# A change to a kernel

A Trainium2 kernel in raw Bass. Each change is traced through the code before it is run; then its result is given, and at the end why.

## The inputs

From the reference program:

~~~python
D_MODEL = 1024
BATCH = 1
SEQ = 512
DEPTH = 2
HEAD_DIM = 64
MLA_HEADS = 6
MLA_NOPE = 64
MLA_ROPE = 32
MLA_V = 64
MLA_QK = MLA_NOPE + MLA_ROPE
Q_LORA = 256
KV_LORA = 128
SWA_HEADS = 6
SWA_KV_HEADS = 2
SWA_GROUP = SWA_HEADS // SWA_KV_HEADS
WINDOW = 128
SB_HEADS = 4
BLOCK = 128
NUM_BUCKETS = 32
MAX_DISTANCE = 128
D_FF = 2816
ROPE_THETA = 10000.0
EPS = 1e-6
MLA_WIDTH = MLA_HEADS * MLA_V
SWA_WIDTH = SWA_HEADS * HEAD_DIM
SB_WIDTH = SB_HEADS * HEAD_DIM
D_MIX = MLA_WIDTH + SWA_WIDTH + SB_WIDTH
IN_SIZES = (Q_LORA, KV_LORA, MLA_ROPE,
            SWA_HEADS * HEAD_DIM, SWA_KV_HEADS * HEAD_DIM, SWA_KV_HEADS * HEAD_DIM,
            3 * SB_HEADS * HEAD_DIM)
D_IN = Q_LORA + KV_LORA + MLA_ROPE + (SWA_HEADS + 2 * SWA_KV_HEADS) * HEAD_DIM + 3 * SB_HEADS * HEAD_DIM
GRID_W = 64
CTX_LEN = 256
D_MIX_2 = D_MODEL
ATT_W = D_MIX_2 // 2
N_HEADS = ATT_W // HEAD_DIM
N_KV_HEADS = 2
GQA_GROUP = N_HEADS // N_KV_HEADS
KV_W = N_KV_HEADS * HEAD_DIM
CONV_K = 31
def setup_inputs(seed=0):
    out = dict(first_inputs(seed))
    for name, value in second_inputs(seed + 1).items():
        if name != "x":
            out[name + "_2"] = value
    return out
def setup_inputs(seed=0):
    import zlib
    import numpy as np
    out = dict(_drawn_inputs(seed))
    spreads = {}
    factors = {'q_a_norm': 5.783,
     'mla_q_norm': 6.277,
     'mla_k_norm': 6.503,
     'swa_q_norm': 5.161,
     'swa_k_norm': 5.638,
     'sinks': 8.0,
     'ctx_2': 4.221,
     'b_ada_2': 5.412,
     'norm_g_2': 8.0,
     'attn_sink_2': 8.0,
     'conv_b_2': 8.0,
     'conv_ln_g_2': 8.0,
     'conv_ln_b_2': 8.0,
     'b_four_2': 8.0,
     'final_g_2': 2.735}
    for name, (base, spread) in spreads.items():
        noise = np.random.default_rng([zlib.crc32(name.encode()), seed]).standard_normal(out[name].shape)
        drawn = base * np.exp(spread * noise) if base else spread * noise
        out[name] = __import__('jax').numpy.asarray(drawn.astype(out[name].dtype))
    for name, factor in factors.items():
        out[name] = (out[name] * factor).astype(out[name].dtype)
    return out
~~~

## The kernel

This version passes the check below. Parts that the changes do not touch are left out, as marked.

~~~python
import numpy as np
import concourse.bass as bass
import concourse.mybir as mybir
from concourse.alu_op_type import AluOpType as ALU
ACT = mybir.ActivationFunctionType
F32 = mybir.dt.float32
F32R = mybir.dt.float32r
I32 = mybir.dt.int32
AX = mybir.AxisListType.X
P = 128
D = 1024
KC = D // P
S = 512
NB = S // P
DEPTH = 2
EPS = 1e-6
D_FF = 2816
FC = D_FF // P
HD = 64
QL, KVL, ROPE = 256, 128, 32
QK = 96
# ... lines 22 to 25 left out
CTX = 256
NCB = CTX // P
B2_H, B2_G = 8, 4
CONV_K = 31
NEG = -1e30
MOD_W, MOD_ADA = 2 * 72, 2 * 24
FIRST_W, FIRST_ADA = 26, 4
FIRST_PE_W = 6
UP_W1 = 4
UP_W2, UP_ADA2 = 2, 2
LAYER_W = (UP_W1 + UP_W2) * (FC // 2)
# ... lines 37 to 51 left out
V2 = dict(ng=0, cw=8, cb=70, lg=72, lb=74, fb=76)
# ... lines 53 to 68 left out
class Queue:
    def __init__(self, prog, eng, name):
        self.prog, self.eng, self.done, self.seen = prog, eng, Counter(prog.nc, name), {}
        self.holder = prog.nc.alloc_semaphore(name + "_hold") if name == "sp_done" else None
    def need(self, *marks):
        for m in marks:
            if m is None:
                continue
            if isinstance(m, (list, tuple)):
                self.need(*m)
                continue
            c = m.counter
            old = self.seen.get(c)
            if old and old[1] == m.coef and old[0] >= m.const:
                continue
            if m.coef == 0 and m.const <= 0:
                continue
            self.seen[c] = (m.const, m.coef)
            self.eng.wait_ge(c.sem, m.const if m.coef == 0 else self.prog.reg * m.coef + m.const)
            if m.coef and self.holder:
                self.eng.sem_inc(self.holder, 1)
    def run(self, ins):
        ins.then_inc(self.done.sem, 1)
        self.done.const += 1
        return self.prog.mark(self.done)
    def load(self, counter, dst, src):
        self.eng.dma_start(dst, src).then_inc(counter.sem, 16)
# ... lines 96 to 100 left out
        self.pe = Queue(self, nc.tensor, "pe_done")
# ... lines 102 to 154 left out
def skewed(items, stages):
    for t in range(len(items) + len(stages) - 1):
        for s, stage in enumerate(stages):
            if 0 <= t - s < len(items):
                stage(items[t - s], t - s)
def build(nc, A, out):
    g = Prog(nc)
    pe, act, dve, sp = g.pe, g.act, g.dve, g.sp
    PE, SC, VE, GP = nc.tensor, nc.scalar, nc.vector, nc.gpsimd
    def exp_ln_tables():
        SC.preload_act_table_set("natural_log_exp_and_others")
    def silu_tables():
        SC.preload_act_table_set("silu_and_others")
# ... lines 168 to 170 left out
    def carve(base, size, items):
        made, off = [], 0
        for name, shape, dt in items:
            made.append(nc.alloc_sbuf_tensor_at(name, list(shape), dt, offset=base + off))
            off += (int(np.prod(shape[1:])) * 4 + 31) // 32 * 32
        assert off <= size, (items[0][0], off, size)
        return made
# ... lines 178 to 180 left out
    mods = sb("mods", [P, FIRST_W + DEPTH * LAYER_W])
# ... lines 182 to 184 left out
    vec2 = [sb(f"vec2_{l}", [P, V2_N]) for l in range(DEPTH)]
# ... lines 186 to 189 left out
    mod = [sb(f"mod{i}", [P, 24]) for i in range(4)]
    gain = [sb(f"gain{i}", [P, KC]) for i in range(4)]
# ... lines 192 to 194 left out
    sq = [sb(f"sq{i}", [P, S]) for i in range(2)]
    tmp = [sb(f"tmp{i}", [P, S]) for i in range(2)]
    rstd = [sb(f"rstd{i}", [P, S]) for i in range(2)]
    base = (nc.sbuf_base if isinstance(nc.sbuf_base, int) else nc.sbuf_base())
    base = (base + 63) // 64 * 64
    KB = 1024
    r_xs, r_stage, r_ring, r_misc = base, base + 32 * KB, base + 40 * KB, base + 72 * KB
    r_arena = base + 88 * KB
    T5_AT = 44 * KB
    arena_size = nc.sbuf_top - r_arena if isinstance(nc.sbuf_top, int) else nc.sbuf_usable_end - r_arena
    xh, xl = carve(r_xs, 32 * KB, [("xh", [P, KC, S], F32R), ("xl", [P, KC, S], F32R)])
    (stage,) = carve(r_stage, 8 * KB, [("stage", [P, 2, D], F32)])
    wh, wl = carve(r_ring, 32 * KB, [("wh", [P, 4, D], F32R), ("wl", [P, 4, D], F32R)])
    ah, al, mstage = carve(r_misc, 16 * KB, [("ah", [P, 2, S], F32R), ("al", [P, 2, S], F32R),
                                             ("mstage", [P, 2, D], F32)])
    (hid,) = carve(r_arena, arena_size, [("hid", [P, FC, S], F32)])
    (wuq, wukv, cq, kpe, _, va, qs, ks, vt, qc, kc, bias) = carve(r_arena, arena_size, [
# ... lines 212 to 214 left out
        ("bias", [P, NB, SWA_H, P], F32)])
    (otok,) = carve(r_arena, 16 * KB, [("otok", [P, NB, D], F32)])
    t5n, t5clamp, t5step, t5sum, posrow, relT, relD, poscol, poscolf = carve(r_arena + T5_AT, arena_size - T5_AT, [
        ("t5n", [P, NB, P], F32), ("t5_clamp", [P, S], F32), ("t5_step", [P, S], F32),
        ("t5_sum", [P, SWA_H, S], F32), ("t5_posrow", [P, S], I32), ("t5_table", [P, N_BUCKETS * SWA_H], F32),
        ("t5_delta", [P, N_BUCKETS * SWA_H], F32), ("t5_poscol", [P, NB], I32), ("t5_poscolf", [P, NB], F32)])
    FIRST_SLOTS = 8
    mfirst, afirst = carve(r_arena, T5_AT, [("mfirst", [P, FIRST_SLOTS, D], F32),
                                            ("afirst", [P, FIRST_W - FIRST_PE_W, P], F32)])
    qf, kf, pr = carve(r_xs, 32 * KB, [("qf", [P, MLA_H, S], F32), ("kf", [P, MLA_H, S], F32),
# ... lines 225 to 242 stand in the diff
    pr2, pt2, otc = carve(r_xs, 32 * KB, [("pr2", [P, 3, 640], F32), ("pt2", [P, 2, 640], F32),
                                          ("otc", [P, NCB, 512], F32)])
    ps = [nc.alloc_psum_tensor(f"ps{i}", [P, 512], F32) for i in range(8)]
    free = [None] * 8
    def C(name, n=P, p0=0, p1=P):
        return cst[p0:p1, CST[name]:CST[name] + n]
# ... lines 249 to 252 left out
    units = dict(n=0, stage_free=[None, None], ring_free=[None] * 4)
    def prep(src):
# ... lines 255 to 258 left out
        landed = sp.load(stage_in[s], stage[:, s, :], src)
# ... lines 260 to 266 left out
    def product(dst, r, xhs, xls, n=KC, chunks=None):
        for k in range(n):
# ... lines 269 to 273 left out
            last = PE.matmul(dst, b, xhs[:, k, :], start=False, stop=(k == n - 1))
        return last
    mod_state = dict(n=0, free=[None, None], acc=[None] * 8)
    def chunk_sums(tile, sums):
        last = {}
# ... lines 279 to 288 left out
    def first_mod_tile(src, t, col, on_pe):
# ... lines 290 to 292 left out
        if on_pe:
            pe.need(landed)
            for k in range(KC):
                ins = PE.matmul(ps[6][:, 3 * col:3 * col + 3], mfirst[:, s, k * P:(k + 1) * P],
# ... lines 297 to 314 left out
    def mod_columns(n, sums):
        pe.need(sums, free[6])
        for j in range(n):
            ins = PE.matmul(ps[6][:, j:j + 1], mod_acc(j), C("ones", 1), start=True, stop=True)
        m = pe.run(ins)
        for j in range(n):
            mod_state["acc"][j] = m
        return m
    def rms_rstd(ss_ap, width, out_ap, *need):
        act.need(*need)
        m = act.run(SC.activation(out_ap, ss_ap, ACT.Ln, bias=eps_col[0:ss_ap.shape[0], :], scale=1.0 / width))
        act.need(m)
        return m, act.run(SC.activation(out_ap, out_ap, ACT.Exp, scale=-0.5))
    eps_col = small[:, 95:96]
    norm_state = dict(sq=[None, None], tmp=[None, None], rs=[None, None], act_sq={})
    def square(k, src, n, x_ready):
        act.need(x_ready, norm_state["sq"][k % 2])
        norm_state["act_sq"][k] = act.run(SC.activation(sq[k % 2][:, 0:n], src[:, k, :], ACT.Square))
    def add_square(k, n, bank):
        if k == 0:
            pe.need(free[bank])
        pe.need(norm_state["act_sq"][k])
        m = pe.run(PE.matmul(ps[bank][:, 0:n], C("ones"), sq[k % 2][:, 0:n], start=(k == 0), stop=(k == KC - 1)))
        norm_state["sq"][k % 2] = norm_state["sum"] = m
    def sum_squares(src, n, bank, x_ready=None):
# ... lines 340 to 350 stand in the diff
        for k in range(KC + 1):
            if k < KC:
                dve.need(norm_state["tmp"][k % 2])
                scaled[k] = dve.run(VE.scalar_tensor_tensor(t_of(k), src[:, k, :], gn[:, k:k + 1], rs, ALU.mult,
                                                            ALU.mult))
                act.need(scaled[k])
                high[k] = act.run(SC.activation(H[:, k, :], t_of(k), ACT.Identity, bias=shift[:, k:k + 1]))
            if k:
                j = k - 1
                dve.need(high[j], scaled[j])
                l = dve.run(VE.scalar_tensor_tensor(L[:, j, :], t_of(j), shift[:, j:j + 1],
                                                    H[:, j, :].bitcast(F32), ALU.add, ALU.subtract))
                norm_state["tmp"][j % 2] = [high[j], l]
                chunks.append(l)
        norm_state["rs"][slot] = l
        return chunks
    def first_load(dst, src):
        return sp.load(misc_in, dst, src)
# ... lines 369 to 389 left out
    for t, (tile, col, pe_tile) in enumerate(first):
        marks[pe_tile] = first_mod_tile(A["wmod"][tile], t, col, pe_tile)
        if t == FIRST_SLOTS:
            x_in = sp.load(misc_in, x[:, :, :], A["xT"])
    pe.need(marks[False])
    for j in range(FIRST_W - FIRST_PE_W):
        ins = PE.matmul(ps[7][:, j:j + 1], afirst[:, j, :], C("ones", 1), start=True, stop=True)
# ... lines 397 to 403 left out
    for quarter, table in ((0.0, sin1), (np.pi / 2, cos1)):
        dve.need(ang_m, m)
        m = dve.run(VE.tensor_scalar(fold[:, :], ang[:, :], float(1 / (2 * np.pi)), float(quarter / (2 * np.pi)),
                                     ALU.mult, ALU.add))
# ... lines 408 to 412 left out
        m = dve.run(VE.scalar_tensor_tensor(fold[:, :], turns[:, :], -TWO_PI_PARTS[0], ang[:, :], ALU.mult, ALU.add))
        for part in TWO_PI_PARTS[1:]:
            dve.need(m)
            m = dve.run(VE.scalar_tensor_tensor(fold[:, :], turns[:, :], -part, fold[:, :], ALU.mult, ALU.add))
        dve.need(m)
        m = dve.run(VE.tensor_scalar(fold[:, :], fold[:, :], float(quarter), float(np.float32(3.1415925)),
                                     ALU.add, ALU.min))
        dve.need(m)
        m = dve.run(VE.tensor_scalar(fold[:, :], fold[:, :], float(np.float32(-3.1415925)), None, ALU.max))
        act.need(m)
        s = act.run(SC.activation(table[:, :], fold[:, :], ACT.Sin))
        dve.need(s)
        m = s
    dve.need(first_done)
# ... lines 427 to 433 stand in the diff
    scratch = nc.dram_tensor("bias_scratch", [SWA_H, P, NB * P], F32, kind="Internal").ap()
    gp = dict(n=0)
    def gp_run(ins):
        ins.then_inc(gp_done, 1)
        gp["n"] += 1
# ... lines 439 to 448 left out
    gp_run(GP.tensor_tensor(t5n[:, 1:NB, :], posf_row[:, 0:NB - 1, :], posf_row[:, 1:NB, :], ALU.subtract))
    gp_run(GP.affine_select(out=t5n[:, :, :], in_=t5n[:, :, :], compare_op=ALU.is_gt, fill=0.0, base=0,
                            pattern=[[0, NB], [1, P]], channel_multiplier=-1))
    gp_run(GP.tensor_tensor(t5n[:, :, :], t5n[:, :, :], posf_row, ALU.add))
    for b in range(NB):
        gp_run(GP.tensor_scalar(t5n[:, b, :], t5n[:, b, :], -1.0, poscolf[:, b:b + 1], ALU.mult, ALU.add))
    gp_run(GP.tensor_tensor(relD[:, SWA_H:], relT[:, SWA_H:], relT[:, :-SWA_H], ALU.subtract))
    n_row = t5n[:, :, :].rearrange("p b k -> p (b k)")
    for b, thr in enumerate(t5_thresholds(), start=1):
        gp_run(GP.tensor_scalar(t5clamp[:, :], n_row, float(thr), float(thr - 1), ALU.min, ALU.max))
        for h in range(SWA_H):
            d = b * SWA_H + h
            dst = t5sum[:, h, :] if b == 1 else t5step[:, :]
            gp_run(GP.tensor_scalar(dst, t5clamp[:, :], float(1 - thr), relD[:, d:d + 1], ALU.add, ALU.mult))
            if b > 1:
                gp_run(GP.tensor_tensor(t5sum[:, h, :], t5sum[:, h, :], t5step[:, :], ALU.add))
    for h in range(SWA_H):
        gp_run(GP.tensor_scalar(t5sum[:, h, :], t5sum[:, h, :], 1.0, relT[:, h:h + 1], ALU.mult, ALU.add))
        gp_run(GP.affine_select(out=t5sum[:, h, 0:P], in_=t5sum[:, h, 0:P], compare_op=ALU.is_ge, fill=NEG, base=0,
# ... lines 468 to 476 stand in the diff
        dve.need(need)
        m = dve.run(VE.tensor_tensor(dstL, src, bmod[:, bass.ds(bias0, n)], ALU.add))
        if half:
            dve.need(m)
            m = dve.run(VE.tensor_scalar(dstL, dstL, 0.5, None, ALU.mult))
        return m
    def make_mod(dstL, dstG, src, bias0, n, gains, need):
        m = mod_part(dstL[:, 0:n], n, src, bias0, need)
        dve.need(m)
        return dve.run(VE.scalar_tensor_tensor(dstG[:, :], dstL[:, 8:16], 1.0, gains, ALU.add, ALU.mult))
    def w_cols(tile, n):
        return mods[:, bass.ds(tile, n)]
    def ffn(unit_row, down_row, round_w, w0, ada0, gate, gate_tile, chunks, following, after_up):
        round_a = 4 - round_w
        silu_tables()
        st = dict(hidden=None)
        tbuf = list(norm_state["tmp"])
        mod_state["acc"] = [norm_state["sq"][j // 4] for j in range(8)]
        def up(i, last=False):
# ... lines 496 to 543 left out
        def split_hidden(k, j):
            src = hid[:, bass.ds(k, 1), :].rearrange("p a n -> p (a n)")
# ... lines 546 to 549 left out
        def down(k, j, first=False, last=False, nxt=None):
# ... lines 551 to 557 left out
            for m in range(KC):
# ... lines 559 to 561 left out
                ins = PE.matmul(ps[m][:, :], b, ah[:, j, :], start=False, stop=last, skip_group_check=True)
# ... lines 563 to 588 left out
    def turn(dst_ap, bank, src_of, n, need):
        pe.need(free[bank], *need)
        for c in range(n):
            ins = PE.transpose(ps[bank][:, c * P:(c + 1) * P], src_of(c), C("ident"))
        return pe.run(ins)
    def mixer1(l, gate, chunks, following):
# ... lines 595 to 606 left out
        n_in = len(IN1_COLS)
        sqf, rsf, tf = list(norm_state["sq"]), list(norm_state["rs"]), list(norm_state["tmp"])
        ssb = (6, 7)
        def in_a(t, _):
# ... lines 611 to 620 left out
        def in_b(t, _):
            bank, m, s = t % 4, T[t], t % 2
            psb = ps[bank]
            act.need(m)
            if t < 3:
                free[bank] = act.run(SC.activation(cq[:, t, :], psb[:, :], ACT.Copy))
            elif t == 3:
                free[bank] = act.run(SC.activation(kpe[HD:QK, :], psb[HD:QK, :], ACT.Copy))
            elif t < 8:
                act.need(sqf[s])
                T[t, "sq"] = act.run(SC.activation(sq[s][:, :], psb[:, :], ACT.Square))
            elif t in (8, 13, 14):
                act.need(tf[s])
                T[t, "v"] = act.run(SC.activation(tmp[s][:, :], psb[:, :], ACT.Copy))
                free[bank] = T[t, "v"]
            elif t < 11:
                free[bank] = act.run(SC.activation(qc[:, t - 9, :], psb[:, :], ACT.Copy, scale=HD ** -0.5))
            else:
                free[bank] = act.run(SC.activation(kc[:, t - 11, :], psb[:, :], ACT.Copy))
        def in_c(t, _):
            bank, s = t % 4, t % 2
            if 4 <= t < 8:
                b = ssb[s]
                pe.need(T[t, "sq"], free[b])
                m = pe.run(PE.matmul(ps[b][:, :], C("blk"), sq[s][:, :], start=True, stop=True))
                sqf[s] = m
                act.need(rsf[s])
                m1, rs = rms_rstd(ps[b][:, :], HD, rstd[s][:, :], m)
                free[b] = m1
                dst = qs[:, t - 4, :] if t < 7 else ks[:, :]
                gcol = qgain if t < 7 else vec1[:, V1["sk"]:V1["sk"] + 1]
                dve.need(rs, T[t], qg_m)
                m = dve.run(VE.scalar_tensor_tensor(dst, ps[bank][:, :], gcol, rstd[s][:, :], ALU.mult, ALU.mult))
                free[bank] = rsf[s] = m
            elif t in (8, 13, 14):
                b = 4 + s
                m = turn(None, b, lambda c: tmp[s][:, c * P:(c + 1) * P], NB, [T[t, "v"]])
                tf[s] = m
                col = {8: 0, 13: 128, 14: 256}[t]
                dve.need(m)
                free[b] = dve.run(VE.tensor_copy(vt[:, :, col:col + P],
                                                 ps[b][:, :].rearrange("p (b n) -> p b n", b=NB)))
        qgain, mqgain = small[:, 0:1], small[:, 1:2]
        dve.need(h_ready)
        dve.run(VE.tensor_scalar(qgain, vec1[:, V1["sq"]:V1["sq"] + 1], HD ** -0.5, None, ALU.mult))
# ... lines 666 to 673 left out
        for j, (c0, n, width, gcol) in enumerate(((0, 2, QL, "qa"), (2, 1, KVL, "kva"))):
# ... lines 675 to 680 left out
            m1, rs = rms_rstd(ps[b][:, :], width, rstd[j][:, :], m)
# ... lines 682 to 704 left out
        free[5], kr_ready = rotate(kr, ps[5], r_)
        items = [(kind, h) for h in range(MLA_H) for kind in ("q", "k")]
        W = {}
        def lat_a(it, n):
# ... lines 709 to 712 left out
            if kind == "q":
                for c in range(2):
                    ins = PE.matmul(ps[b][0:QK, :], wuq[:, c, h * QK:(h + 1) * QK], cq[:, c, :],
# ... lines 716 to 725 left out
        def lat_b(it, n):
# ... lines 727 to 732 left out
            m1, rs = rms_rstd(ps[b2][0:QK, :], QK, rstd[s][0:QK, :], m)
# ... lines 734 to 775 left out
        def at_a(it, n):
            kind, h, b = it
            bank = n % 4
            L = (b + 1) * P
# ... lines 780 to 786 left out
        def at_b(it, n):
            kind, h, b = it
            bank, L, s, c = n % 4, (b + 1) * P, n % 3, n % 16
# ... lines 790 to 829 left out
        def at_c(it, n):
            kind, h, b = it
            L, s, t = (b + 1) * P, n % 3, n % 2
# ... lines 833 to 841 left out
        def at_d(it, n):
# ... lines 843 to 846 left out
            for k in range(b + 1):
                v = va[:, k, h * HD:(h + 1) * HD] if kind == "mla" else vt[:, k, 128 + h * HD:128 + (h + 1) * HD]
                ins = PE.matmul(ps[bank][:, 0:HD], ptr_[:, t, k * P:(k + 1) * P], v, start=(k == 0), stop=(k == b))
# ... lines 850 to 867 left out
        def sw_a(it, n):
            kv, b = it
            r0 = kv * HD
            for which, kb in ((0, b), (1, b - 1)):
# ... lines 872 to 875 left out
                for j in range(SWA_G):
                    ins = PE.matmul(ps[bank][:, j * P:(j + 1) * P], qs[r0:r0 + HD, j, b * P:(b + 1) * P],
# ... lines 878 to 925 left out
        def sw_d(it, n):
# ... lines 927 to 930 left out
            for j in range(SWA_G):
                o = ps[bank][:, j * HD:(j + 1) * HD]
                PE_last = b == 0
                ins = PE.matmul(o, swl[t][:, j * P:(j + 1) * P], vt[:, b, kv * HD:(kv + 1) * HD], start=True, stop=PE_last)
                if b:
                    ins = PE.matmul(o, swu[t][:, j * P:(j + 1) * P], vt[:, b - 1, kv * HD:(kv + 1) * HD],
# ... lines 937 to 981 left out
        norm_state.update(sq=[None, None], rs=[None, None], tmp=[None, None])
        for t in range(KC):
# ... lines 984 to 988 left out
            m = pe.run(product(ps[bank][:, :], r, xh, xl))
            units["ring_free"][r] = m
            dve.need(m)
            upd = free[bank] = dve.run(VE.scalar_tensor_tensor(x[:, t, :], ps[bank][:, :], gate[:, t:t + 1], x[:, t, :],
                                                               ALU.mult, ALU.add))
# ... lines 994 to 997 left out
    def layer1(l):
        unit0, n_in = l * (2 * 2 * FC), len(IN1_COLS)
# ... lines 1000 to 1002 left out
        ready.append(prep(u1("gu", unit0)))
        ready.append(prep(u1("gu", unit0 + 1)))
        w_at = FIRST_W + l * LAYER_W
        b0 = l * 72
        vr = [make_mod(mod[0], gain[0], w_cols(b0, 16), b0, 16, vec1[:, 0:8], in_vec), None, None]
# ... lines 1008 to 1025 stand in the diff
        mod_state.update(n=0, free=[None, None], acc=[None] * 8)
        ready.clear()
        for i in range(8):
            free[i] = None
        norm_state.update(sq=[None, None], rs=[None, None], tmp=[None, None])
        g.barrier()
        g.end_layer()
    block2(nc, g, A, out, locals())
def block2(nc, g, A, out, env):
    pe, act, dve, sp = g.pe, g.act, g.dve, g.sp
    PE, SC, VE = nc.tensor, nc.scalar, nc.vector
# ... lines 1037 to 1042 stand in the diff
    (cn, sn, cnc, snc, w4, acc, accc, ot2, otc, ab, pr2, pt2) = (
        env[k] for k in "cn sn cnc snc w4 acc accc ot2 otc ab pr2 pt2".split())
    (sq, tmp, rstd, small, mod, gain, fin_g, misc_in, out_done, square, add_square) = (
        env[k] for k in "sq tmp rstd small mod gain fin_g misc_in out_done square add_square".split())
    mods_ada = env["mods_ada"]
    cos1, sin1, eps_col, norm_state = env["cos1"], env["sin1"], env["eps_col"], env["norm_state"]
    exp_ln_tables, silu_tables = env["exp_ln_tables"], env["silu_tables"]
    n_in = len(IN2_COLS)
    sp.load(misc_in, cos1[:, :], A["cos2"])
    sp.load(misc_in, sin1[:, :], A["sin2"])
    sp.load(misc_in, hctx[:, :, :], A["ctxT"])
    for l in range(DEPTH):
        sp.load(misc_in, env["vec2"][l][:, :], A["vec2"][l])
    first = sp.load(misc_in, env["sink2_row"][:, :],
# ... lines 1057 to 1063 left out
    for l in range(DEPTH):
        for v in range(2):
            mods_ready = make_mod(mod[2 * v + l], gain[2 * v + l], env["mods_ada"][:, 24 * l:24 * (l + 1), v],
                                  MOD_W + 24 * l, 24, env["vec2"][l][:, 0:8], None)
    dve.run(VE.tensor_scalar(env["sink2_neg"][:, :], env["sink2_row"][:, :], -1.0, None, ALU.mult))
    def layer2(l):
        with_ctx = l < DEPTH - 1
        vec2, modL, modC = env["vec2"][l], mod[l], mod[2 + l]
        sink2_row, sink2_neg = (env[k][:, l * B2_H:(l + 1) * B2_H] for k in ("sink2_row", "sink2_neg"))
        X = dict(n=S, nb=NB, H=xh, L=xl, q=q2, k=k2, v=v2, ga=ga, u=u2, gc=gc, fu=fu, gf=gf, acc=acc, ot=ot2,
# ... lines 1074 to 1085 stand in the diff
        def streams(t):
            return (0, 1) if with_ctx or t in (4, 5) else (0,)
        SZ = (X, Z)
        def run_product(t, z, chunks=None):
            bank, r = 2 * z + t % 2, T["unit", t]
            pe.need(free[bank])
            T[t, z] = pe.run(product(ps[bank][:, 0:SZ[z]["n"]], r, SZ[z]["H"], SZ[z]["L"], chunks=chunks))
            if z == streams(t)[-1]:
                units["ring_free"][r] = T[t, z]
        def in_a(t, _):
            nxt = A["win2"][l * n_in + t + 2] if t + 2 < n_in else A["wout2"][l * KC + t + 2 - n_in]
# ... lines 1097 to 1099 left out
            run_product(t, 0, None if t else hx_chunks)
        def in_z(t, _):
            if 1 in streams(t):
                pe.need(hc)
                run_product(t, 1)
        def in_b(t, z):
            if z in streams(t):
                st = SZ[z]
                n = st["n"]
                bank = 2 * z + t % 2
                src = ps[bank][:, 0:n]
                act.need(T[t, z])
                if t < 4 or t == 4:
                    dst = st["q"][:, t, :] if t < 4 else st["k"][:, :]
                    T[t, z, "e"] = free[bank] = act.run(
                        SC.activation(dst, src, ACT.Copy, scale=HD ** -0.5 if t < 4 else 1.0))
                elif t == 5:
                    b_ = tmp[z][:, 0:n]
                    act.need(bufs["tmp"][z])
                    T[t, z, "e"] = free[bank] = act.run(SC.activation(b_, src, ACT.Copy))
                elif t < 8:
                    T[t, z, "e"] = free[bank] = act.run(SC.activation(st["u"][:, t - 6, :], src, ACT.Copy, scale=0.5))
                elif t < 10:
# ... lines 1123 to 1129 stand in the diff
                elif t < 14:
                    free[bank] = act.run(SC.activation(st["fu"][:, t - 12, :], src, ACT.Copy))
                elif t < 16:
                    free[bank] = act.run(SC.activation(st["gf"][:, t - 14, :], src, ACT.Silu))
                else:
                    free[bank] = act.run(SC.activation(st["ga"][:, t - 16, :], src, ACT.Silu))
        def in_c(t, _):
            if t <= 4:
                bank = 4 + t % 2
                dst = q2[:, t, :] if t < 4 else k2[:, :]
                pe.need(T[t, 0, "e"], free[bank])
                m = pe.run(PE.matmul(ps[bank][:, :], C("rot2"), dst, start=True, stop=True))
                dve.need(m, bufs["ctmp"][t % 2])
                a = free[bank] = dve.run(VE.tensor_tensor(rstd[t % 2][:, :], ps[bank][:, :], sin1[:, :], ALU.mult))
                b_ = dve.run(VE.tensor_tensor(dst, dst, cos1[:, :], ALU.mult))
                dve.need(a, b_)
                bufs["ctmp"][t % 2] = dve.run(VE.tensor_tensor(dst, dst, rstd[t % 2][:, :], ALU.add))
            elif t == 5:
                for z in streams(t):
                    st = SZ[z]
                    bank = 6 + z
                    m = turn(None, bank, lambda c: tmp[z][:, c * P:(c + 1) * P], st["nb"], [T[t, z, "e"]])
                    bufs["tmp"][z] = m
# ... lines 1153 to 1182 stand in the diff
            for b in range(nb):
                for c in range(2):
                    bank = (b * 2 + c) % 2
                    pe.need(free[bank])
                    m = pe.run(PE.matmul(ps[bank][:, 0:256], st["fu"][:, c, b * P:(b + 1) * P], C("cdsd", 256),
                                         start=True, stop=True))
                    act.need(m, st_ab[0] if zi else None)
                    free[bank] = abm = act.run(SC.activation(ab[:, b, c, :], ps[bank][:, 0:256], ACT.Copy))
            pe.need(abm, tabs)
            for c in range(2):
                bank = 2 + c
                pe.need(free[bank])
                for b in range(nb):
                    PE.matmul(ps[bank][:, 0:n], ab[:, b, c, 0:P], st["cn"][:, b, :], start=(b == 0), stop=False)
                    ins = PE.matmul(ps[bank][:, 0:n], ab[:, b, c, P:2 * P], st["sn"][:, b, :], start=False,
                                    stop=(b == nb - 1))
                m = pe.run(ins)
                act.need(m)
                f_m = free[bank] = act.run(SC.activation(st["fu"][:, c, :], ps[bank][:, 0:n], ACT.Copy))
            st_ab = [m]
            st["four"] = []
            for o in range(2):
                bank = 4 + o
                pe.need(free[bank], f_m)
                for c in range(2):
                    ins = PE.matmul(ps[bank][:, 0:n], w4[:, c, o * P:(o + 1) * P], st["fu"][:, c, :],
                                    start=(c == 0), stop=(c == 1))
                m = pe.run(ins)
                dve.need(m)
                y = st["gf"][:, o, :]
# ... lines 1213 to 1253 stand in the diff
        W, pbuf, ptbuf, smf = {}, [None] * 3, [None] * 2, [None] * 8
        def locs(z, b):
            return [] if z else [kb for kb in (b - 1, b, b + 1) if 0 <= kb < NB]
        def scol(slot, j):
            return small[:, 8 * slot + j:8 * slot + j + 1]
        def at_a(it, n):
# ... lines 1260 to 1262 left out
            lo = locs(z, b)
            bank = 2 * (n % 2)
            if lo:
                pe.need(free[bank])
                W[it, 0] = pe.run(PE.matmul(ps[bank][:, 0:len(lo) * P], q, k2[r0:r0 + HD, lo[0] * P:(lo[-1] + 1) * P],
                                            start=True, stop=True))
            pe.need(free[bank + 1])
            W[it, 1] = pe.run(PE.matmul(ps[bank + 1][:, 0:CTX], q, k2c[r0:r0 + HD, :], start=True, stop=True))
        def at_b(it, n):
            z, b, h = it
            lo, bank, s, c = locs(z, b), 2 * (n % 2), n % 3, n % 8
            nl = len(lo) * P
            L, K = ps[bank][:, 0:nl], ps[bank + 1][:, 0:CTX]
# ... lines 1276 to 1302 left out
        def at_c(it, n):
# ... lines 1304 to 1316 left out
            free[5] = act.run(SC.activation(pt2[:, t, nl * P:(nl + NCB) * P], ps[5][:, 0:CTX], ACT.Copy))
            W[it, "pt"].append(free[5])
        def at_d(it, n):
            z, b, h = it
            lo, t, c, bank = locs(z, b), n % 2, n % 8, 6 + n % 2
            r0 = (h // B2_G) * HD
            vals = [v2[:, kb, r0:r0 + HD] for kb in lo] + [v2c[:, cb, r0:r0 + HD] for cb in range(NCB)]
            pe.need(W[it, "pt"], free[bank])
            for i, v in enumerate(vals):
                ins = PE.matmul(ps[bank][:, 0:HD], pt2[:, t, i * P:(i + 1) * P], v, start=(i == 0),
                                stop=(i == len(vals) - 1))
            m = pe.run(ins)
            ptbuf[t] = m
# ... lines 1330 to 1337 stand in the diff
            pass
        for st in order:
            n, nb = st["n"], st["nb"]
            H, L = st["H"], st["L"]
            if st is X and with_ctx:
                g.barrier()
            tf = [None, None]
            for f in range(KC):
                if f < 4:
# ... lines 1347 to 1349 left out
                    m = free[bank] = dve.run(VE.tensor_tensor(tmp[s][:, 0:n], ps[bank][:, 0:n], st["ga"][:, f, :],
                                                              ALU.mult))
                    src = tmp[s][:, 0:n]
                else:
                    m = None
                    src = (st["gc"] if f < 6 else st["gf"])[:, f % 2, :]
                act.need(m)
                h = act.run(SC.activation(H[:, f, :], src, ACT.Copy))
# ... lines 1358 to 1363 left out
        norm_state.update(sq=[None, None], rs=[None, None], tmp=[list(tf), list(tf)])
        for t in range(KC):
            if t + 2 < KC:
                ready.append(prep(A["wout2"][l * KC + t + 2]))
            elif l + 1 < DEPTH:
                ready.append(prep(A["win2"][(l + 1) * n_in + t + 2 - KC]))
            r, split = ready.pop(0)
            for z, st in enumerate((X, Z) if with_ctx else (X,)):
# ... lines 1372 to 1374 left out
                m = pe.run(product(ps[bank][:, 0:n], r, st["H"], st["L"]))
                units["ring_free"][r] = m
                dve.need(m)
                free[bank] = dve.run(VE.scalar_tensor_tensor(st["res"][:, t, :], ps[bank][:, 0:n],
                                                             st["gate"][:, 16 + t:17 + t], st["res"][:, t, :],
                                                             ALU.mult, ALU.add))
                if st is X:
                    square(t, x, S, free[bank])
                    if t:
                        add_square(t - 1, S, 7)
# ... lines 1385 to 1391 stand in the diff
                                            ALU.mult, ALU.mult))
        sp.need(m)
        m = sp.load(out_done, out[:, k, :], x[:, k, :])
    sp.need(m)
def constants():
# ... lines 1397 to 1404 left out
    put("mean256", np.full((P, P), 1 / 256, f))
# ... lines 1406 to 1443 left out
    cnc, snc = dft(CTX)
    return dict(cst=c, upmask=up, cos2=np.cos(a2).astype(f), sin2=np.sin(a2).astype(f), cn=cn, sn=sn, cnc=cnc, snc=snc)
# ... lines 1446 to 1448 left out
    I = {k: np.asarray(v) for k, v in inputs.items()}
# ... lines 1450 to 1499 left out
~~~

## The check

Each version is built for the chip and then run in the instruction-level simulator with its race detector on. The run must end, and the outputs must be finite and agree with the reference within bounds. A version can fail by a data race, a semaphore race, a deadlock, NaN or inf, wrong values, a read of memory that it has not written, or a refusal by the build. The simulator fills memory that was never written with NaN and refuses most reads of bytes that still belong to an earlier tile.

## Change 1, to the kernel above

~~~diff
--- before.py
+++ after.py
@@ -225,18 +225,18 @@
                                        ("pr", [P, 3, S], F32)])
     ptr_, kpr, ones_wide = carve(r_misc, 16 * KB, [("pt", [P, 2, S], F32), ("kpr", [P, S], F32),
                                                    ("ones_wide", [P, S], F32)])
-    (hctx, ch, cl, q2, k2, v2, ga, u2, gc, fu, gf, k2c, v2c, u2c, gcc, fuc, gfc
+    (hctx, ch, cl, q2, k2, v2, ga, u2, gc, fu, gf, k2c, v2c, u2c, gcc, fuc, gfc, acc
      ) = carve(r_arena, arena_size, [
         ("hctx", [P, KC, CTX], F32), ("ch", [P, KC, CTX], F32R), ("cl", [P, KC, CTX], F32R),
         ("q2", [P, 4, S], F32), ("k2", [P, S], F32), ("v2", [P, NB, P], F32), ("ga", [P, 4, S], F32),
         ("u2", [P, 2, S], F32), ("gc", [P, 2, S], F32), ("fu", [P, 2, S], F32), ("gf", [P, 2, S], F32),
         ("k2c", [P, CTX], F32), ("v2c", [P, NCB, P], F32),
         ("u2c", [P, 2, CTX], F32), ("gcc", [P, 2, CTX], F32),
-        ("fuc", [P, 2, CTX], F32), ("gfc", [P, 2, CTX], F32)])
+        ("fuc", [P, 2, CTX], F32), ("gfc", [P, 2, CTX], F32), ("acc", [P, 2, S], F32)])
     cn, sn, ab = carve(r_xs, 32 * KB, [("cn", [P, NB, S], F32), ("sn", [P, NB, S], F32),
                                        ("ab", [P, NB, 2, 256], F32)])
-    acc, accc, cnc, snc, w4 = carve(r_arena + 8 * KB, 16 * KB, [
-        ("acc", [P, 2, S], F32), ("accc", [P, 2, CTX], F32), ("cnc", [P, NCB, CTX], F32),
+    accc, cnc, snc, w4 = carve(r_arena + 8 * KB, 16 * KB, [
+        ("accc", [P, 2, CTX], F32), ("cnc", [P, NCB, CTX], F32),
         ("snc", [P, NCB, CTX], F32), ("w4", [P, 2, 256], F32)])
     ot2, q2c, gac = carve(r_misc, 16 * KB, [("ot2", [P, NB, 512], F32), ("q2c", [P, 4, CTX], F32),
                                             ("gac", [P, 4, CTX], F32)])
@@ -340,11 +340,12 @@
         for k in range(KC):
             square(k, src, n, x_ready)
             add_square(k, n, bank)
-    def modulate(src, n, gn, shift, H, L, vec_ready, operands_free, bank=7, slot=0):
+    def norm_scale(n, bank, slot=0):
+        act.need(norm_state["rs"][slot])
+        free[bank], r = rms_rstd(ps[bank][:, 0:n], D, rstd[slot][:, 0:n], norm_state["sum"])
+        return r
+    def modulate(src, n, gn, shift, H, L, vec_ready, operands_free, r, slot=0):
         rs, t_of, chunks = rstd[slot][:, 0:n], lambda k: tmp[k % 2][:, 0:n], []
-        act.need(norm_state["rs"][slot])
-        m1, r = rms_rstd(ps[bank][:, 0:n], D, rs, norm_state["sum"])
-        free[bank] = m1
         scaled, high = {}, {}
         dve.need(r, vec_ready, operands_free)
         act.need(vec_ready, operands_free)
@@ -427,7 +428,7 @@
     first = ps[6][:, 0:3 * (FIRST_PE_W + FIRST_ADA)].rearrange("p (t v) -> p t v", v=3)
     dve.run(VE.tensor_copy(mods[:, 0:FIRST_PE_W], first[:, 0:FIRST_PE_W, 0]))
     dve.run(VE.tensor_copy(mods_ada[:, 0:FIRST_ADA, :], first[:, FIRST_PE_W:, 1:3]))
-    dve.run(VE.tensor_copy(mods[:, FIRST_PE_W:FIRST_W], ps[7][:, 0:FIRST_W - FIRST_PE_W]))
+    free[7] = dve.run(VE.tensor_copy(mods[:, FIRST_PE_W:FIRST_W], ps[7][:, 0:FIRST_W - FIRST_PE_W]))
     gp_in = nc.alloc_semaphore("gp_in")
     gp_done = nc.alloc_semaphore("gp_done")
     bias_stored = nc.alloc_semaphore("bias_stored")
@@ -468,9 +469,15 @@
                                 pattern=[[-1, P]], channel_multiplier=1))
         GP.dma_start(scratch[h], t5sum[:, h, :]).then_inc(bias_stored, 16)
     GP.wait_ge(bias_stored, 16 * SWA_H)
+    exp_ln_tables()
+    act.need(free[7], x_in)
+    sum_squares(x, S, 7)
+    norm_scale(S, 7)
     g.barrier()
     sp.need(x_in)
     g.end_layer()
+    norm_state.update(sq=[None, None], rs=[None, None], tmp=[None, None])
+    free[6] = free[7] = None
     def u1(name, row):
         return A[name][bass.ds(row, 1)].rearrange("a p n -> (a p) n")
     def mod_part(dstL, n, src, bias0, need, half=False):
@@ -1008,18 +1015,17 @@
         def later_mods():
             vr[1] = make_mod(mod[1], gain[1], w_cols(b0 + 24, 24), b0 + 24, 24, vec1[:, 8:16], free[6])
             vr[2] = make_mod(mod[2], gain[2], w_cols(b0 + 48, 16), b0 + 48, 16, vec1[:, 16:24], free[6])
-        exp_ln_tables()
-        sum_squares(x, S, 7)
-        h = modulate(x, S, gain[0], mod[0], xh, xl, vr[0], None)
+        h = modulate(x, S, gain[0], mod[0], xh, xl, vr[0], None, None)
         ffn(unit0, l * 2 * FC, UP_W1, w_at, 0, mod[0][:, 16:24], b0 + 16, h,
             [u1("win1", l * n_in), u1("win1", l * n_in + 1)], later_mods)
-        h = modulate(x, S, gain[1], mod[1], xh, xl, vr[1], norm_state["sum"], bank=0)
+        h = modulate(x, S, gain[1], mod[1], xh, xl, vr[1], norm_state["sum"], norm_scale(S, 0))
         mixer1(l, mod[1][:, 16:24], h,
                [u1("wout1", l * KC), u1("wout1", l * KC + 1), u1("gu", unit0 + 2 * FC), u1("gu", unit0 + 2 * FC + 1)])
-        h = modulate(x, S, gain[2], mod[2], xh, xl, vr[2], norm_state["sum"])
+        h = modulate(x, S, gain[2], mod[2], xh, xl, vr[2], norm_state["sum"], norm_scale(S, 7))
         ffn(unit0 + 2 * FC, l * 2 * FC + FC, UP_W2, w_at + UP_W1 * (FC // 2),
             FIRST_ADA + l * (UP_ADA2 * (FC // 2)), mod[2][:, 16:24], b0 + 64, h,
             [u1("win2", 0), u1("win2", 1)], lambda: None)
+        norm_scale(S, 0)
     with nc.Fori(0, DEPTH, engines=g.engines) as l:
         layer1(l)
         units.update(n=0, stage_free=[None, None], ring_free=[None] * 4)
@@ -1037,6 +1043,7 @@
     (prep, product, ready, units, free, ps, C, u1, turn, make_mod, sum_squares, modulate, rms_rstd) = (
         env[k] for k in ("prep", "product", "ready", "units", "free", "ps", "C", "u1", "turn", "make_mod",
                          "sum_squares", "modulate", "rms_rstd"))
+    norm_scale = env["norm_scale"]
     (x, xh, xl, hctx, q2, k2, v2, ga, u2, gc, fu, gf, q2c, k2c, v2c, gac, u2c, gcc, fuc, gfc) = (
         env[k] for k in "x xh xl hctx q2 k2 v2 ga u2 gc fu gf q2c k2c v2c gac u2c gcc fuc gfc".split())
     ch, cl = env["ch"], env["cl"]
@@ -1074,12 +1081,12 @@
                  cn=cn, sn=sn, res=x, gate=modL)
         Z = dict(n=CTX, nb=NCB, H=ch, L=cl, q=q2c, k=k2c, v=v2c, ga=gac, u=u2c, gc=gcc, fu=fuc, gf=gfc, acc=accc,
                  ot=otc, cn=cnc, sn=snc, res=hctx, gate=modC)
-        if l == 0:
-            sum_squares(x, S, 7)
-        hx_chunks = modulate(x, S, gain[l], modL, xh, xl, mods_ready, norm_state["sum"])
+        hx_chunks = modulate(x, S, gain[l], modL, xh, xl, mods_ready, norm_state["sum"] if l else None,
+                             norm_scale(S, 7) if l else None)
         hx = hx_chunks[-1]
         sum_squares(hctx, CTX, 6)
-        hc = modulate(hctx, CTX, gain[2 + l], modC, ch, cl, mods_ready, norm_state["sum"], bank=6, slot=1)[-1]
+        hc = modulate(hctx, CTX, gain[2 + l], modC, ch, cl, mods_ready, norm_state["sum"],
+                      norm_scale(CTX, 6, slot=1), slot=1)[-1]
         silu_tables()
         T = {}
         bufs = dict(sq=list(norm_state["sq"]), tmp=list(norm_state["tmp"]), ctmp=list(norm_state["rs"]))
@@ -1123,7 +1130,7 @@
                     act.need(bufs["sq"][z])
                     e = free[bank] = act.run(SC.activation(sq[z][:, 0:n], src, ACT.Tanh, scale=0.5))
                     dve.need(e, T[t - 2, z, "e"])
-                    bufs["sq"][z] = dve.run(VE.scalar_tensor_tensor(st["u"][:, t - 8, :], sq[z][:, 0:n], 1.0,
+                    bufs["sq"][z] = st["u", t - 8] = dve.run(VE.scalar_tensor_tensor(st["u"][:, t - 8, :], sq[z][:, 0:n], 1.0,
                                                                     st["u"][:, t - 8, :], ALU.add, ALU.mult))
                 elif t < 12:
                     free[bank] = act.run(SC.activation(st["gc"][:, t - 10, :], src, ACT.Silu))
@@ -1153,30 +1160,71 @@
                     dve.need(m)
                     free[bank] = dve.run(VE.tensor_copy(st["v"][:, :, :],
                                                         ps[bank][:, 0:st["n"]].rearrange("p (b n) -> p b n", b=st["nb"])))
-        skewed(list(range(n_in)), [in_a, lambda t, _: (in_z(t, _), in_b(t, 0)), lambda t, _: (in_b(t, 1), in_c(t, _))])
+        act_streams = (X, Z) if with_ctx else (X,)
+        def conv_and_norm():
+            for zi, st in enumerate(act_streams):
+                n, u, ac = st["n"], st["u"], st["acc"]
+                last = [None, None]
+                for j, tap in enumerate([CONV_K // 2] + [t for t in range(CONV_K) if t != CONV_K // 2]):
+                    d = tap - CONV_K // 2
+                    lo, hi = max(0, -d), min(n, n - d)
+                    for c in range(2):
+                        w = vec2[:, V2["cw"] + c * CONV_K + tap:V2["cw"] + c * CONV_K + tap + 1]
+                        dve.need(last[c], st["u", c])
+                        if j == 0:
+                            last[c] = dve.run(VE.tensor_scalar(ac[:, c, :], u[:, c, :], w,
+                                                               vec2[:, V2["cb"] + c:V2["cb"] + c + 1], ALU.mult, ALU.add))
+                        else:
+                            last[c] = dve.run(VE.scalar_tensor_tensor(ac[:, c, lo:hi], u[:, c, lo + d:hi + d], w,
+                                                                      ac[:, c, lo:hi], ALU.mult, ALU.add))
+                        yield
+                yield "taps"
+                pe.need(last, free[6])
+                for c in range(2):
+                    ins = PE.matmul(ps[6][:, 0:n], C("mean256"), ac[:, c, :], start=(c == 0), stop=(c == 1))
+                m = pe.run(ins)
+                dve.need(m)
+                for c in range(2):
+                    cen = free[6] = dve.run(VE.tensor_tensor(ac[:, c, :], ac[:, c, :], ps[6][:, 0:n], ALU.subtract))
+                yield
+                act.need(cen, bufs["sq"])
+                for c in range(2):
+                    a = act.run(SC.activation(sq[c][:, 0:n], ac[:, c, :], ACT.Square))
+                pe.need(a, free[6])
+                for c in range(2):
+                    ins = PE.matmul(ps[6][:, 0:n], C("mean256"), sq[c][:, 0:n], start=(c == 0), stop=(c == 1))
+                m = pe.run(ins)
+                bufs["sq"] = [m, m]
+                act.need(bufs["ctmp"])
+                free[6], rs = rms_rstd(ps[6][:, 0:n], 1, rstd[zi][:, 0:n], m)
+                yield
+                dve.need(rs)
+                for c in range(2):
+                    st["ln", c] = dve.run(VE.scalar_tensor_tensor(ac[:, c, :], ac[:, c, :],
+                                                                  vec2[:, V2["lg"] + c:V2["lg"] + c + 1],
+                                                                  rstd[zi][:, 0:n], ALU.mult, ALU.mult))
+                yield
+        aside = conv_and_norm()
+        def beside(n):
+            for _ in range(n):
+                if next(aside, None) == "taps":
+                    return True
+        taps = dict(done=False)
+        def in_aside(t, _):
+            if t >= 9 and not taps["done"]:
+                taps["done"] = beside(6 if with_ctx else 5)
+        skewed(list(range(n_in)), [in_a, lambda t, _: (in_z(t, _), in_b(t, 0)),
+                                   lambda t, _: (in_b(t, 1), in_c(t, _), in_aside(t, _))])
         g.barrier()
         sp.load(misc_in, cn[:, :, :], A["cn"])
         sp.load(misc_in, sn[:, :, :], A["sn"])
         sp.load(misc_in, cnc[:, :, :], A["cnc"])
         sp.load(misc_in, snc[:, :, :], A["snc"])
         tabs = sp.load(misc_in, w4[:, :, :], A["w4"][l])
-        act_streams = (X, Z) if with_ctx else (X,)
-        for st in act_streams:
-            n, u, ac = st["n"], st["u"], st["acc"]
-            last = [None, None]
-            for j, tap in enumerate([CONV_K // 2] + [t for t in range(CONV_K) if t != CONV_K // 2]):
-                d = tap - CONV_K // 2
-                lo, hi = max(0, -d), min(n, n - d)
-                for c in range(2):
-                    w = vec2[:, V2["cw"] + c * CONV_K + tap:V2["cw"] + c * CONV_K + tap + 1]
-                    dve.need(last[c])
-                    if j == 0:
-                        last[c] = dve.run(VE.tensor_scalar(ac[:, c, :], u[:, c, :], w,
-                                                           vec2[:, V2["cb"] + c:V2["cb"] + c + 1], ALU.mult, ALU.add))
-                    else:
-                        last[c] = dve.run(VE.scalar_tensor_tensor(ac[:, c, lo:hi], u[:, c, lo + d:hi + d], w,
-                                                                  ac[:, c, lo:hi], ALU.mult, ALU.add))
-            st["conv"] = last
+        exp_ln_tables()
+        while not taps["done"]:
+            taps["done"] = beside(8)
+        beside(3)
         for zi, st in enumerate(act_streams):
             n, nb = st["n"], st["nb"]
             abm = None
@@ -1213,41 +1261,7 @@
                 free[bank] = dve.run(VE.scalar_tensor_tensor(y, ps[bank][:, 0:n],
                                                              vec2[:, V2["fb"] + o:V2["fb"] + o + 1], y,
                                                              ALU.add, ALU.mult))
-        exp_ln_tables()
-        sf = [None, None]
-        for st in act_streams:
-            n, ac = st["n"], st["acc"]
-            pe.need(st["conv"], free[6], free[7])
-            for c in range(2):
-                ins = PE.matmul(ps[6][:, 0:n], C("mean256"), ac[:, c, :], start=(c == 0), stop=(c == 1))
-            m = pe.run(ins)
-            dve.need(m)
-            for c in range(2):
-                cen = dve.run(VE.tensor_tensor(ac[:, c, :], ac[:, c, :], ps[6][:, 0:n], ALU.subtract))
-            free[6] = cen
-            for c in range(2):
-                act.need(cen, sf[c])
-                a = act.run(SC.activation(sq[c][:, 0:n], ac[:, c, :], ACT.Square))
-                pe.need(a)
-                m = sf[c] = pe.run(PE.matmul(ps[7][:, 0:n], C("mean256"), sq[c][:, 0:n], start=(c == 0), stop=(c == 1)))
-            zi = 0 if st is X else 1
-            m1, rs = rms_rstd(ps[7][:, 0:n], 1, rstd[zi][:, 0:n], m)
-            free[7] = m1
-            dve.need(rs)
-            for c in range(2):
-                st["ln", c] = dve.run(VE.scalar_tensor_tensor(ac[:, c, :], ac[:, c, :],
-                                                              vec2[:, V2["lg"] + c:V2["lg"] + c + 1],
-                                                              rstd[zi][:, 0:n], ALU.mult, ALU.mult))
-        silu_tables()
-        for st in act_streams:
-            for c in range(2):
-                act.need(st["ln", c])
-                a = act.run(SC.activation(st["acc"][:, c, :], st["acc"][:, c, :], ACT.Silu,
-                                          bias=vec2[:, V2["lb"] + c:V2["lb"] + c + 1]))
-                dve.need(a)
-                dve.run(VE.tensor_tensor(st["gc"][:, c, :], st["gc"][:, c, :], st["acc"][:, c, :], ALU.mult))
         g.barrier()
-        exp_ln_tables()
         items = [(0, b, h) for b in range(NB) for h in range(B2_H)]
         if with_ctx:
             items += [(1, b, h) for b in range(NCB) for h in range(B2_H)]
@@ -1330,8 +1344,20 @@
             dve.need(m, W[it, "r"])
             smf[c] = free[bank] = dve.run(VE.tensor_scalar(SZ[z]["ot"][:, b, h * HD:(h + 1) * HD], ps[bank][:, 0:HD],
                                                            scol(c, 7), None, ALU.mult))
-            act.need(None)
+            if n >= 4:
+                beside(3)
         skewed(items, [at_a, at_b, at_c, at_d])
+        for _ in aside:
+            pass
+        silu_tables()
+        for st in act_streams:
+            for c in range(2):
+                act.need(st["ln", c])
+                a = act.run(SC.activation(st["acc"][:, c, :], st["acc"][:, c, :], ACT.Silu,
+                                          bias=vec2[:, V2["lb"] + c:V2["lb"] + c + 1]))
+                dve.need(a)
+                dve.run(VE.tensor_tensor(st["gc"][:, c, :], st["gc"][:, c, :], st["acc"][:, c, :], ALU.mult))
+        exp_ln_tables()
         g.barrier()
         order = [Z, X] if with_ctx else [X]
         if with_ctx:
@@ -1385,7 +1411,7 @@
         add_square(KC - 1, S, 7)
     for l in range(DEPTH):
         layer2(l)
-    _, r = rms_rstd(ps[7][:, :], D, rstd[0][:, :], norm_state["sum"])
+    r = norm_scale(S, 7)
     dve.need(r)
     for k in range(KC):
         m = dve.run(VE.scalar_tensor_tensor(x[:, k, :], x[:, k, :], fin_g[:, k:k + 1], rstd[0][:, :],
~~~

### Trace

1. Hunks in order.
 - Carve: `acc` leaves the `r_arena + 8 * KB` carve and becomes the last item of the block-2 arena list (4 KiB); `accc, cnc, snc, w4` slide down 4 KiB.
 - `norm_scale(n, bank, slot)` is split out of `modulate`, which now takes `r`.
 - `free[7]` is set from the copy of `ps[7]`.
 - The prologue gains `exp_ln_tables()`, `sum_squares(x, S, 7)`, `norm_scale(S, 7)` and state resets.
 - `layer1` drops its own sum; each iteration ends with `norm_scale(S, 0)`.
 - `block2` imports `norm_scale`; at l == 0 `modulate` receives None.
 - `in_b` records `st["u", t - 8]`.
 - Convolution and layer norm become the generator `conv_and_norm`, stepped in the input loop, after the barrier and in `at_d`. It uses `ps[6]`, `sq`, `rstd`.
 - The old blocks go; the SiLU product moves after attention; the final norm uses `norm_scale`.

2. Space and overlay. The block-2 list was 8+8+8 (`hctx`, `ch`, `cl`), 8+2+2+8 (`q2`, `k2`, `v2`, `ga`), 4×4, 1+1, 4×2 = 70 KiB; `acc` occupies 70 to 74 KiB. `arena_size` depends on tensors whose lines are left out, so the margin cannot be formed. `accc` is now at 8 to 10 KiB, `cnc` 10 to 12, `snc` 12 to 14, `w4` 14 to 16, all inside `ch`. The carve uses 8 of its 16 KiB. The new `acc` overlaps nothing named in the block-2 list.

3. Prologue sum. `act.need(free[7], x_in)`, then eight Squares of x into `sq[k % 2]`. Does ACT read x before it lands? `x_in` is the mark of that load. If later loads share `misc_in`, could their increments fill the count, which the Trainium skill's DMA page warns of? ACT waits `free[7]` first. That mark follows `dve.need(first_done)`, whose producing line is left out, but the copied `ps[6]`/`ps[7]` columns need the first tiles consumed. Nothing printed shows a later load still in flight on that counter.

4. Can the Squares overwrite something in `sq`? Whether `fold`, `ang` or `posf_row` alias it is left out. Any DVE use issued before the `free[7]` copy is behind that mark. ACT's own Sin reads are behind it too: DVE waits for each Sin (`dve.need(s)`) before the `free[7]` copy. An alias read by GpSimd would be on unseen lines. `eps_col` has its writer on an unseen line too; a DVE writer in the prologue would also be covered by `free[7]`.

5. PSUM bank 7 in the prologue. PE wrote columns 0 to 19; DVE copied them; `add_square(0)` does `pe.need(free[bank])` with bank 7. The copy therefore finishes before the first `start=True` matmul. Squares alternate: k = 2 waits `norm_state["sq"][0]`, the matmul of k = 0. `norm_scale` waits `norm_state["sum"]` from k = 7, and Exp waits Ln inside `rms_rstd`. This closes.

6. Carry into the loop. `rstd[0]` is written by ACT before `g.barrier()`, and DVE reads it in the first `modulate` with `r=None`. On iteration 1 the producer is the end-of-layer `norm_scale(S, 0)`, also before `g.barrier()`. Is bank 0 really holding the sums after the second ffn? The first ffn call is followed by a norm from bank 0 both before and after the change, and the second is the same function, so the sums are there. Nothing printed between writes `rstd[0]`: `make_mod` touches `mod` and `gain` only.

7. Activation tables. The first `modulate` now runs without `exp_ln_tables()` in the loop, but it uses only Identity. The norm after ffn already ran without a table call between ffn and it, so what the left-out ffn tail leaves served it before the change. The end-of-layer Ln and Exp rely on the same fact. ffn begins with `silu_tables()`. Closed.

8. Stale marks. `norm_state.update(...)` and `free[6] = free[7] = None` remove the prologue's marks. `norm_state["sum"]` survives, but the loop's first `modulate` passes `None` for operands. ffn's `mod_state["acc"]` takes `norm_state["sq"]`, now None; the PE readers of `sq` finished before the barrier.

9. Block 2, l == 0: `modulate(..., None, None)` reads `rstd[0]` written before the loop's last barrier; xh/xl readers are also behind it. l == 1: bank 7 holds the sums from `add_square(..., 7)`, and `norm_scale(S, 7)` waits `norm_state["sum"]`. The hctx path keeps bank 6, slot 1. The positional order of the signature matches each call.

10. Taps beside the products. `t` runs 0 to 19 (columns 16 to 19 are `ga`), so `in_aside` acts for t = 9 to 19, 11 calls. In the third stage with t = 9, `in_b(9, 0)` ran one round earlier, so `st["u", 0]` and `st["u", 1]` exist. With context: 6 per call; 60 steps after ten, and the eleventh does 61, 62 and meets "taps". So the Z taps, which write `accc` inside `ch`, do not start while `ch` feeds PE. X's taps write `acc`, outside `ch`. Without context: 55, then after the barrier `beside(8)` does the last 7 and meets "taps".

11. Data order in the taps. `dve.need(last[c], st["u", c])` orders each read-modify-write of `ac`. `u2` has no further printed writer.

12. After the barrier, `exp_ln_tables()` and `beside(3)`: means (PE waits `last, free[6]`), centring (DVE waits the matmul), Squares (ACT waits `cen` and `bufs["sq"]`), variance (PE waits `a, free[6]`), Ln/Exp (ACT waits `bufs["ctmp"]`), gain (DVE waits `rs`). Could the gain overwrite `ac` under the Squares? `rs` follows `m`, which follows `a`. Closed. Fourier uses banks 0 to 5 and ACT Copy.

13. Z beside attention. From n = 4, `beside(3)` runs after `at_d` has set `free[bank]`. If bank 6 held `at_d`'s output, PE waits the DVE evacuation. The generator leaves `free[6]` as `cen` or as the Ln mark, and the next even `at_d` does `pe.need(..., free[bank])`. No yield lies between a matmul into `ps[6]` and the issue of its last reader, so groups never interleave in the bank. Attention banks 0 to 5 and 7 are disjoint. Calls n = 4 to 47 give 44 × 3 steps against 62 taps, one marker and three stages; no remainder is left for `for _ in aside`. All waits name earlier-issued instructions, so no cycle arises.

14. Scratch under attention: `sq` and `rstd` are used by the aside; the printed attention lines use `pt2`, `small` and `ot`. Part of `at_b` and `at_c` is left out. The `small` columns end at 63, below `eps_col` at 95. `rstd[1]` belongs to Z, whose earlier readers are before the barrier.

15. SiLU tail. ACT waits `st["ln", c]`; DVE waits `a`; then `exp_ln_tables()` and `g.barrier()` precede both the reads of `gc` and the write to `ch` over `accc`. The key `st["ln", c]` exists for X and, at l == 0, Z after the drain. The removed `act.need(None)` waited on nothing.

16. Forecast. No fault follows from the printed lines. The riskiest new access is the aside's shared use of `ps[6]`, closed by `pe.need(last, free[6])` and `at_d`'s `pe.need(W[it, "pt"], free[bank])`. Residual risk is the arena's size and the hidden prologue aliases. A pass is expected.

Verdict before the run: it passes the check (chance of passing: 80 in 100).

### Result

The version passed the check.

## Why change 1 passed

A near version failed with a data race:

~~~text
PsumBankConflict: PSUM bank conflict (core 0): PE WRITE(ps7) and the earlier DVE READ(ps7) both use PSUM bank 7, partitions 0-31, and nothing orders them: the earlier instruction is DVE instruction #182 and engine PE is only synchronized with DVE instructions through #179.
Prior Instruction I-661 : DVE TensorCopy out=[dt.float32@mods_set+6:[[158, 128], [1, 20]]] in=[dt.float32@ps7_set:[[512, 128], [1, 20]]]  update:S[dve_done]++1
[cut]
~~~

From that version to this one:

~~~diff
--- before.py
+++ after.py
@@ -429,5 +429,5 @@
     dve.run(VE.tensor_copy(mods[:, 0:FIRST_PE_W], first[:, 0:FIRST_PE_W, 0]))
     dve.run(VE.tensor_copy(mods_ada[:, 0:FIRST_ADA, :], first[:, FIRST_PE_W:, 1:3]))
-    dve.run(VE.tensor_copy(mods[:, FIRST_PE_W:FIRST_W], ps[7][:, 0:FIRST_W - FIRST_PE_W]))
+    free[7] = dve.run(VE.tensor_copy(mods[:, FIRST_PE_W:FIRST_W], ps[7][:, 0:FIRST_W - FIRST_PE_W]))
     gp_in = nc.alloc_semaphore("gp_in")
     gp_done = nc.alloc_semaphore("gp_done")
@@ -471,5 +471,5 @@
     GP.wait_ge(bias_stored, 16 * SWA_H)
     exp_ln_tables()
-    act.need(m, x_in)
+    act.need(free[7], x_in)
     sum_squares(x, S, 7)
     norm_scale(S, 7)
@@ -1131,5 +1131,5 @@
                     e = free[bank] = act.run(SC.activation(sq[z][:, 0:n], src, ACT.Tanh, scale=0.5))
                     dve.need(e, T[t - 2, z, "e"])
-                    bufs["sq"][z] = dve.run(VE.scalar_tensor_tensor(st["u"][:, t - 8, :], sq[z][:, 0:n], 1.0,
+                    bufs["sq"][z] = st["u", t - 8] = dve.run(VE.scalar_tensor_tensor(st["u"][:, t - 8, :], sq[z][:, 0:n], 1.0,
                                                                     st["u"][:, t - 8, :], ALU.add, ALU.mult))
                 elif t < 12:
@@ -1171,5 +1171,5 @@
                     for c in range(2):
                         w = vec2[:, V2["cw"] + c * CONV_K + tap:V2["cw"] + c * CONV_K + tap + 1]
-                        dve.need(last[c], st.get(("u", c)))
+                        dve.need(last[c], st["u", c])
                         if j == 0:
                             last[c] = dve.run(VE.tensor_scalar(ac[:, c, :], u[:, c, :], w,
~~~

The easiest place to break was PSUM bank 7 in the prologue. DVE copies twenty columns out with `VE.tensor_copy(mods[:, FIRST_PE_W:FIRST_W], ps[7][:, 0:FIRST_W - FIRST_PE_W])`, and the new `sum_squares(x, S, 7)` then makes PE write the same bank.

In this version the copy's mark is stored in `free[7]`. `add_square` at k == 0 does `pe.need(free[bank])`, so PE waits for the copy itself; `act.need(free[7], x_in)` also puts the first Square behind it.

The near version kept no mark of that copy, so the wait on `free[bank]` did not cover it, and ACT waited on `m`, by the printed `m = s` the mark of the last Sin, an ACT instruction that had itself waited for the last DVE write of `fold`. The message shows the outcome: the earlier access is DVE instruction #182, a TensorCopy from `ps7` with 20 columns, while PE is synchronized with DVE only through #179. Two copies, into `mods` and `mods_ada`, lie between the `m` chain and that third copy, which agrees with a wait ending at #179.

The rule is the message's: a PE write and a DVE read of one bank and quadrant need an order. The PSUM page of the Trainium skill agrees, and says the hardware raises an error instead of stalling.

The other differing lines replace `st.get(("u", c))` with a recorded `st["u", c]`; no run printed shows what that alone would cause.

The trace in hindsight. The forecast was right. Step 5 decided it: the copy's mark in `free[7]` meets `pe.need(free[bank])` before the first matmul, exactly the pair the near version's message names. Step 16 ranked the `ps[6]` sharing as riskiest instead.

Step 10 recounts correctly: 62 taps plus a marker, 60 after ten calls, the marker in the eleventh; without context 55, then 7 left.

Step 13 holds: `at_d` uses `6 + n % 2`, so bank 6 is the one bank that attention shares with the generator, and its other banks, 0 to 5 and 7, are disjoint from it. The waits on `free[6]` cover the shared one.

Steps 2, 3, 4 and 14 leaned on left-out lines; the pass settles their doubts for the simulator: space, prologue aliases, the load count and scratch use.

To carry over. When work on a PSUM bank is moved up beside an earlier reader of that bank, check that the mark waited on is that of the bank's last reader, not of an earlier instruction on the same engine.
